# A change to a kernel

A Trainium2 kernel in Tile. Each change is traced through the code before it is run; then its result is given, and at the end why.

## The inputs

From the reference program:

~~~python
D_MODEL = 1024
BATCH = 1
SEQ = 512
DEPTH = 2
GRID_W = 64
CTX_LEN = 256
MIX_WIDTH = D_MODEL
RET_WIDTH = MIX_WIDTH // 2
POOL_WIDTH = MIX_WIDTH - RET_WIDTH
RET_HEADS = 4
RET_HEAD_DIM = RET_WIDTH // RET_HEADS
RET_CHUNK = 128
POOL_WINDOWS = (2, 4, 8, 16)
POOL_GROUPS = len(POOL_WINDOWS)
POOL_GROUP_DIM = POOL_WIDTH // POOL_GROUPS
IN_PROJ_WIDTH = 4 * RET_WIDTH + POOL_WIDTH
IN_PROJ_SPLITS = (RET_WIDTH, 2 * RET_WIDTH, 3 * RET_WIDTH, 4 * RET_WIDTH)
N_GROUPS = 4
EXPERTS_PER_GROUP = 8
N_EXPERTS = N_GROUPS * EXPERTS_PER_GROUP
TOP_K = 2
EXPERT_FF = D_MODEL // 2
MOE_BLOCK = 128
ROPE_BASE = 10000.0
NORM_EPS = 1e-6
kernel_name = "hybrid_retention_pool_hmoe_dit"
_drawn_inputs = setup_inputs
def setup_inputs(seed: int = 0) -> dict:
    key = jax.random.key(seed)
    ks = jax.random.split(key, 24)
    f32 = jnp.float32
    def nrm(k, shape, scale):
        return jax.random.normal(k, shape, f32) * scale
    gamma0 = 1.0 - 2.0 ** (-5.0 - np.arange(RET_HEADS, dtype=np.float32))
    logit0 = jnp.asarray(np.log(gamma0 / (1.0 - gamma0)), f32)
    return {
        "x": nrm(ks[0], (BATCH, SEQ, D_MODEL), 1.0),
        "c": nrm(ks[1], (BATCH, D_MODEL), 1.0),
        "ctx": nrm(ks[2], (BATCH, CTX_LEN, D_MODEL), 1.0),
        "c_ctx": nrm(ks[3], (D_MODEL,), 1.0),
        "ada_w": nrm(ks[4], (DEPTH, D_MODEL, 6 * D_MODEL), 0.5 * D_MODEL ** -0.5),
        "ada_b": nrm(ks[5], (DEPTH, 6 * D_MODEL), 0.02),
        "norm1_g": 1.0 + nrm(ks[6], (DEPTH, D_MODEL), 0.1),
        "w_in": nrm(ks[7], (DEPTH, D_MODEL, IN_PROJ_WIDTH), D_MODEL ** -0.5),
        "decay_fwd": logit0[None, :] + nrm(ks[8], (DEPTH, RET_HEADS), 0.05),
        "decay_bwd": logit0[None, :] + nrm(ks[9], (DEPTH, RET_HEADS), 0.05),
        "pool_w": nrm(ks[10], (DEPTH, POOL_GROUPS, POOL_GROUP_DIM, POOL_GROUP_DIM), POOL_GROUP_DIM ** -0.5),
        "pool_scale": 1.0 + nrm(ks[11], (DEPTH, POOL_WIDTH), 0.1),
        "w_out": nrm(ks[12], (DEPTH, MIX_WIDTH, D_MODEL), MIX_WIDTH ** -0.5),
        "norm2_g": 1.0 + nrm(ks[13], (DEPTH, D_MODEL), 0.1),
        "router_g_w": nrm(ks[14], (DEPTH, D_MODEL, N_GROUPS), D_MODEL ** -0.5),
        "router_g_b": nrm(ks[15], (DEPTH, N_GROUPS), 0.01),
        "router_e_w": nrm(ks[16], (DEPTH, D_MODEL, N_EXPERTS), D_MODEL ** -0.5),
        "router_e_b": nrm(ks[17], (DEPTH, N_EXPERTS), 0.01),
        "exp_w_gate": nrm(ks[18], (DEPTH, N_EXPERTS, D_MODEL, EXPERT_FF), D_MODEL ** -0.5),
        "exp_w_up": nrm(ks[19], (DEPTH, N_EXPERTS, D_MODEL, EXPERT_FF), D_MODEL ** -0.5),
        "exp_w_down": nrm(ks[20], (DEPTH, N_EXPERTS, EXPERT_FF, D_MODEL), EXPERT_FF ** -0.5),
        "final_norm_g": 1.0 + nrm(ks[21], (D_MODEL,), 0.1),
    }
def setup_inputs(seed=0):
    import zlib
    import numpy as np
    out = dict(_drawn_inputs(seed))
    spreads = {}
    factors = {'router_g_b': 32.017, 'router_e_b': 6.64}
    for name, (base, spread) in spreads.items():
        noise = np.random.default_rng([zlib.crc32(name.encode()), seed]).standard_normal(out[name].shape)
        drawn = base * np.exp(spread * noise) if base else spread * noise
        out[name] = __import__('jax').numpy.asarray(drawn.astype(out[name].dtype))
    for name, factor in factors.items():
        out[name] = (out[name] * factor).astype(out[name].dtype)
    return out
~~~

## The kernel

This version passes the check below. Parts that the changes do not touch are left out, as marked.

~~~python
import math
from contextlib import ExitStack
import concourse.bass as bass
import concourse.tile as tile
from concourse import mybir
from concourse._compat import with_exitstack
F32 = mybir.dt.float32
F16 = mybir.dt.float16
BF16 = mybir.dt.bfloat16
I32 = mybir.dt.int32
U32 = mybir.dt.uint32
AF = mybir.ActivationFunctionType
# ... lines 13 to 15 left out
D = 1024
NLAT = 512
NCTX = 256
DEPTH = 2
H = 4
KC = 8
NE = 32
FF = 512
CAP = 96
WS = 64.0
IWS = 1.0 / WS
VS = 1024.0
EPS = 1e-6
KSC = 128.0 ** -0.5
WINS = (2, 4, 8, 16)
# ... lines 31 to 37 stand in the diff
@with_exitstack
def kernel_body(ctx: ExitStack, tc: tile.TileContext, a: dict, out: bass.AP):
    nc = tc.nc
    pc = ctx.enter_context(tc.tile_pool(name="const", bufs=1))
    pg = ctx.enter_context(tc.tile_pool(name="g", bufs=NG))
    prw = ctx.enter_context(tc.tile_pool(name="r", bufs=NR))
    pw = ctx.enter_context(tc.tile_pool(name="w", bufs=10))
    ps_ = ctx.enter_context(tc.tile_pool(name="s", bufs=6))
    pp = ctx.enter_context(tc.tile_pool(name="p", bufs=8, space=bass.MemoryType.PSUM))
    pd = ctx.enter_context(tc.tile_pool(name="d", bufs=1, space=bass.MemoryType.DRAM))
    ctx.enter_context(tc.manual_schedule())
    def G(shape, dt, name):
        return pg.tile(shape, dt, name=name, tag="G")
    def R(shape, dt, name):
        return prw.tile(shape, dt, name=name, tag="R")
    def W(shape, dt, name="wt"):
        return pw.tile(shape, dt, name=name, tag="W")
    def S(shape, dt=F32, name="st"):
        return ps_.tile(shape, dt, name=name, tag="S")
    def P(shape, name="pt"):
        return pp.tile(shape, F32, name=name, tag="P")
    V, A, Q, T = nc.vector, nc.scalar, nc.gpsimd, nc.tensor
    modr = [pd.tile([4, 2, D], F32, name=f"modr{l}") for l in range(DEPTH)]
    xs = [pd.tile([6 * 128, D], F32, name=f"xs{l}") for l in range(DEPTH)]
# ... lines 62 to 66 left out
    def mod_item(l, sec, q):
        return ("mod", l, sec, q), a["ada_w"][l, :, sec * D:(sec + 1) * D].rearrange(
            "(p c) f -> p c f", c=KC)[:, 2 * q:2 * q + 2, :], [128, 2, D]
    def win_item(l, g, hf):
        return ("win", l, g, hf), a["w_in"][l, g, hf * 512:(hf + 1) * 512, :].rearrange(
# ... lines 72 to 85 left out
    ada_plan = [[[] for _ in range(20)]]
    for n in ADA_PE:
        ada_plan[0][n].append(pk.pop(0))
    for n in ADA_DVE:
        ada_plan[0][n].append(mk.pop(0))
    assert not pk and not mk
    mk = [(1, s, q) for s in range(2, 6) for q in range(4)]
    ada_plan.append([[mod_item(*mk[n - 4])] if n > 3 else [] for n in range(20)])
    for l in range(DEPTH):
        if l:
            items += [win_item(l, g, hf) for g in (4, 0) for hf in range(2)]
        else:
            for n in (0, 1, "w0", 2, 3, "w1", 4, 5, 6, 7):
                items.append(win_item(0, 4, int(n[1])) if isinstance(n, str) else ada_item(0, 0, n))
        for n in range(20):
            mi, sub = divmod(n, 4)
            if sub < 2 and l <= mi < 4:
                items.append(win_item(l, MATS[mi + 1], sub))
            if mi == 4 and sub >= 2:
                items.append(wout_item(l, 0, sub - 2))
            items += ada_plan[l][n]
        items += [wout_item(l, 1, 0), wout_item(l, 1, 1)]
        ex = [exp_item(l, e, m, hf) for e in range(NE) for m in range(3) for hf in range(2)]
        items += ex[:2]
        items += ex[2:]
    st = {"nl": 0, "ng": 0, "depth": 4}
    raws = {}
    def pump():
        while st["nl"] < len(items) and st["nl"] - st["ng"] < st["depth"]:
            key, src, shape = items[st["nl"]]
# ... lines 116 to 118 left out
            st["nl"] += 1
    def get(*key):
        assert items[st["ng"]][0] == key, (items[st["ng"]][0], key)
        if key not in raws:
            st["depth"] = max(st["depth"], 1)
            pump()
        t = raws.pop(key)
        st["ng"] += 1
        return t
    cf = pc.tile([128, a["cf"].shape[1]], F32, name="cf")
    cvt = pc.tile([128, 80], F32, name="cv")
# ... lines 130 to 132 left out
    sel = pc.tile([128, KC, 32], F32, name="sel")
# ... lines 134 to 138 left out
    xt = []
    for j in range(2):
        t = G([128, 2, D], F32, "x")
        nc.sync.dma_start(out=t, in_=x_src[j * 256:(j + 1) * 256, :].rearrange("(t p) d -> p t d", p=128))
        xt.append(t)
    nc.sync.dma_start(out=cf[:, 0:CF0], in_=a["cf"][:, 0:CF0])
    st["depth"] = 5
# ... lines 146 to 152 left out
    ident = cslice(128)
# ... lines 154 to 165 left out
    par = pc.tile([128, a["par"].shape[1]], F32, name="par")
    rw = par[:, 0:2 * KC * 36].rearrange("p (l c n) -> p l c n", l=2, c=KC)
    rb = par[:, 576:576 + 72].rearrange("p (l n) -> p l n", l=2)
    psc = par[:, 648:656].rearrange("p (l g) -> p l g", l=2)
    V.memset(sel, 0.0)
    A.activation(sel[:, :, 0:2], cv, AF.Silu)
    ones_c = pc.tile([128, 1], F32, name="ones_c")
    V.memset(ones_c, 1.0 / 128.0)
    mhalf = pc.tile([128, 8], F32, name="mhalf")
    V.memset(mhalf, -0.5)
    ones32 = pc.tile([128, 32], F32, name="ones32")
    V.memset(ones32, 1.0)
# ... lines 178 to 183 stand in the diff
    dneg = pc.tile([128, 128], F32, name="dneg")
    lg = pc.tile([128, 16], F32, name="lg")
    nlg = pc.tile([128, 16], F32, name="nlg")
    lg128 = pc.tile([128, 16], F32, name="lg128")
    cdec = pc.tile([128, 16], F32, name="cdec")
    kdec = pc.tile([128, 16], F32, name="kdec")
    def decay_tables():
        lgx = pc.tile([128, 4, 16], F32, name="lgx")
        u, z, z2, acc = (lgx[:, i, :] for i in range(4))
        V.tensor_scalar(u, dec, -1.0, None, op0=ALU.mult)
        V.tensor_tensor(u, u, dec, op=ALU.max)
        A.activation(u, u, AF.Exp, scale=-1.0)
        V.tensor_scalar(z, u, 2.0, None, op0=ALU.add)
        V.reciprocal(z, z)
        V.tensor_tensor(z, z, u, op=ALU.mult)
        V.tensor_tensor(z2, z, z, op=ALU.mult)
# ... lines 200 to 205 left out
        V.tensor_tensor(acc, acc, z, op=ALU.mult)
        V.tensor_scalar(lg, dec, 0.0, None, op0=ALU.min)
        V.scalar_tensor_tensor(lg, acc, -2.0, lg, op0=ALU.mult, op1=ALU.add)
        V.tensor_scalar(nlg, lg, -1.0, None, op0=ALU.mult)
        V.tensor_scalar(lg128, lg, 128.0, None, op0=ALU.mult)
        A.activation(cdec, lg128, AF.Exp)
        for j in range(4):
            V.tensor_scalar(kdec[:, 4 * j:4 * j + 4], lg[:, 4 * j:4 * j + 4], pcol[:, j % 2:j % 2 + 1], None, op0=ALU.mult)
        A.activation(kdec, kdec, AF.Exp)
    abT = [pc.tile([128, 16, 2], F32, name=f"abT{l}") for l in range(DEPTH)]
    adaps = {}
    ada_late = []
    def ada_chunk(l, s, c):
        first, last = (c % 2 == 0, c % 2 == 1) if s == 0 else (c == 0, c == KC - 1)
        if first:
            adaps[l, s] = P([128, 512], "adap")
        pt = adaps[l, s]
        raw = get("ada", l, s, c)
        for j in range(4):
# ... lines 225 to 228 left out
            T.matmul(pt[32 * j:32 * j + 32, :], lhsT=lhs, rhs=rhs, start=first, stop=last)
# ... lines 230 to 233 left out
        bt = W([128, 512], F32, "adab")
        if s == 0:
            V.tensor_copy(bt, pt)
            ada_late.append((l, c // 2, bt))
            return
        nc.sync.dma_start(out=bt, in_=a["adab1"])
        V.tensor_tensor(bt, pt, bt, op=ALU.add)
# ... lines 241 to 245 left out
    def mod_chunk(l, sec, q):
        nv = 2 if l == 0 or sec < 2 else 1
        raw = get("mod", l, sec, q)
        if q == 0:
            accs[l, sec] = R([128, nv, D], F32, "acc")
        if q == 2 and sec >= 2:
            bt = W([128, 512], F32, "adab")
            nc.sync.dma_start(out=bt[0:64 * nv], in_=a["adab"][l, sec - 2, 0:64 * nv])
            gt = None
            if sec == 4:
                gt = W([128, 512], F32, "adag")
# ... lines 257 to 267 left out
        if q == 3:
            mod_done.append((l, sec, nv))
    mod_done = []
    def mod_sums(keep=0):
        while len(mod_done) > keep:
            l, sec, nv = mod_done.pop(0)
            acc = accs.pop((l, sec))
            if sec < 2:
                pt = P([128, KC, 2], "abp")
                for m in range(KC):
                    for v in range(2):
                        T.matmul(pt[:, m, v:v + 1], lhsT=acc[:, v, m * 128:(m + 1) * 128], rhs=ones32[:, 0:1],
                                 start=True, stop=True)
                o = abT[l].rearrange("p (s m) v -> p s m v", s=2)[:, sec]
                V.tensor_tensor(o, pt, adac[:, l, sec].unsqueeze(2).to_broadcast([128, KC, 2]), op=ALU.add)
                if sec:
                    V.scalar_tensor_tensor(o, o, 1.0, adac[:, l, 2].unsqueeze(2).to_broadcast([128, KC, 2]),
# ... lines 285 to 287 left out
            bt, gt = adabg.pop((l, sec))
            pt = P([128, 512], "adap")
            for j in range(2 * nv):
                T.matmul(pt[32 * j:32 * j + 32, :], lhsT=ones32, rhs=acc[:, j // 2, (j % 2) * 512:(j % 2 + 1) * 512],
                         start=True, stop=True)
            V.tensor_tensor(bt[0:np_], pt[0:np_], bt[0:np_], op=ALU.add)
# ... lines 294 to 297 left out
            for j in range(2 * nv):
                nc.sync.dma_start(out=modr[l][sec - 2, j // 2, (j % 2) * 512:(j % 2 + 1) * 512].unsqueeze(0),
                                  in_=bt[32 * j:32 * j + 1, :])
    def ada_columns():
        while ada_late:
            l, q, bt = ada_late.pop(0)
            tp = P([128, 2, 2, 2], "abp")
            for m in range(4):
                T.matmul(tp[:, m // 2, m % 2, :], lhsT=bt[:, m * 128:(m + 1) * 128], rhs=colsel, start=True, stop=True)
            o = abT[l].rearrange("p (s q m) v -> p s q m v", s=2, q=4)[:, :, q]
            ad = adac[:, l].rearrange("p k (q m) -> p k q m", q=4)
            for sec in range(2):
                V.tensor_tensor(o[:, sec], tp[:, sec], ad[:, sec, q].unsqueeze(2).to_broadcast([128, 2, 2]), op=ALU.add)
            V.scalar_tensor_tensor(o[:, 1], o[:, 1], 1.0, ad[:, 2, q].unsqueeze(2).to_broadcast([128, 2, 2]),
                                   op0=ALU.add, op1=ALU.mult)
    def mod_rows(l, sec, nv=2, tmp_=True):
        t = (R if tmp_ else G)([128, nv, D], F32, "modrow")
        nc.scalar.dma_start(out=t, in_=modr[l][sec, 0:nv].unsqueeze(0).to_broadcast([128, nv, D]))
        return t
    rwa = pc.tile([128, 2, KC, 36], F32, name="rwa")
    rba = pc.tile([128, 2, 36], F32, name="rba")
    def rms(xin, eng=None):
        sq = W([128, D], BF16, "sqj")
        ss = S([128, 1], F32, "ss")
        A.activation(sq, xin, AF.Square, accum_out=ss)
        (eng or V).tensor_scalar(ss, ss, 1.0 / D, EPS, op0=ALU.mult, op1=ALU.add)
        Q.tensor_tensor(ss, ss, mhalf[:, 0:1], op=ALU.pow)
        return ss
    def conv_half(t, hi, lo):
        A.activation(hi, t, AF.Copy, scale=WS)
        V.scalar_tensor_tensor(lo, t, WS, hi, op0=ALU.mult, op1=ALU.subtract)
    convs = {}
    def conv_w(kind, l, g, hf):
        if hf == 0:
            convs[kind, l, g] = (G([128, KC, 512], F16, "whi"), G([128, KC, 512], F16, "wlo"))
        hi, lo = convs[kind, l, g]
        t = get(kind, l, g, hf)
        conv_half(t, hi[:, 4 * hf:4 * hf + 4, :], lo[:, 4 * hf:4 * hf + 4, :])
        pump()
    def mm3(o, lh, ll, rh, rl, first, last):
        T.matmul(o, lhsT=lh, rhs=rh, start=first, stop=False)
        T.matmul(o, lhsT=lh, rhs=rl, start=False, stop=False)
        T.matmul(o, lhsT=ll, rhs=rh, start=False, stop=last)
    def split(hi, lo, src, eng=None):
        A.activation(hi, src, AF.Copy)
        (eng or V).tensor_tensor(lo, src, hi, op=ALU.subtract)
    SEGS = ((0, 0, 4), (1, 4, 2))
    def x_transpose(xtiles, v, chunks, dst):
        nt = SEGS[v][2]
        pts = [P([128, 512], "xT") for _ in chunks]
        for i in range(nt):
            for pt, c in zip(pts, chunks):
                T.transpose(pt[:, i * 128:(i + 1) * 128],
                            xtiles[i // 2][:, i % 2, c * 128:(c + 1) * 128], ident)
        for pt, c in zip(pts, chunks):
            A.copy(dst[c // 4][:, c % 4, :nt * 128] if v == 0 else dst[0][:, c, :], pt[:, :nt * 128])
    def alloc_hT():
        return (G([128, KC, 512], F16, "hTh"), G([128, KC, 512], F16, "hTl"), G([128, 2, KC, 256], F16, "hTc"))
    mod_pend = []
    def mod_flush(keep=0):
        while len(mod_pend) > keep:
            lo, tmp, hi, eng = mod_pend.pop(0)
            eng.tensor_tensor(lo, tmp, hi, op=ALU.subtract)
    def modulate(l, hT, src, v, c, in_sbuf):
# ... lines 362 to 365 left out
        hi = hTh[:, c, :] if v == 0 else hTc[:, 0, c, :]
        lo = hTl[:, c, :] if v == 0 else hTc[:, 1, c, :]
        if in_sbuf:
            V.tensor_scalar(src, src, sc, sh, op0=ALU.mult, op1=ALU.add)
            A.activation(hi, src, AF.Copy)
            tmp = src
        else:
            tmp = W([128, 512], F32, "hmod")[:, :n]
            V.tensor_scalar(tmp, src, sc, sh, op0=ALU.mult, op1=ALU.add)
            A.activation(hi, src, AF.Identity, scale=sc, bias=sh)
        mod_pend.append((lo, tmp, hi, Q if c % 2 else V))
        mod_flush(2)
    def x_transpose_mod(l, xtiles, hT, v, chunks=range(KC)):
        nt = SEGS[v][2]
        gs_ = 4 if v == 0 else 2
        for c0 in chunks[::gs_]:
            pts = [P([128, 512], "xT") for _ in range(gs_)]
            for i in range(nt):
                for c in range(c0, c0 + gs_):
                    T.transpose(pts[c - c0][:, i * 128:(i + 1) * 128],
                                xtiles[i // 2][:, i % 2, c * 128:(c + 1) * 128], ident)
# ... lines 387 to 389 left out
    def norm_in_place(xtiles, eng=None):
        late = None
        for i in range(2 * len(xtiles)):
            xx = xtiles[i // 2][:, i % 2, :]
            ss = rms(xx, eng)
            if late:
                (eng or V).tensor_scalar(late[0], late[0], late[1], None, op0=ALU.mult)
            late = xx, ss
        (eng or V).tensor_scalar(late[0], late[0], late[1], None, op0=ALU.mult)
    def proj_T(hT, wt, col, do_ctx=True, do_lat=True):
        hTh, hTl, hTc = hT
        hi, lo = wt
        sl = slice(col * 128, (col + 1) * 128)
        pl = pcx = None
        if do_lat:
            pl = P([128, 512], "pjl")
            for c in range(KC):
                mm3(pl, hi[:, c, sl], lo[:, c, sl], hTh[:, c, :], hTl[:, c, :], c == 0, c == KC - 1)
        if do_ctx:
            pcx = P([128, 512], "pjc")[:, 0:256]
            for c in range(KC):
                mm3(pcx, hi[:, c, sl], lo[:, c, sl], hTc[:, 0, c, :], hTc[:, 1, c, :], c == 0, c == KC - 1)
        return pl, pcx
    def pool_lat(hT, wt, pls, chunks, groups=range(4)):
        hi, lo = wt
        for c in chunks:
            for g in groups:
                sl = slice(g * 128, (g + 1) * 128)
                mm3(pls[g], hi[:, c, sl], lo[:, c, sl], hT[0][:, c, :], hT[1][:, c, :], c == 0, c == KC - 1)
    def proj_v(hT, wt, vt):
        hTh, hTl, hTc = hT
        hi, lo = wt
        sl = slice(256, 384)
        for t0, nt in ((0, 4), (4, 2)):
            pv = P([128, 4, 128], "pjv")
            for i in range(nt):
                for c in range(KC):
# ... lines 427 to 430 left out
                    mm3(pv[:, i, :], ah, al, hi[:, c, sl], lo[:, c, sl], c == 0, c == KC - 1)
            A.activation(vt[:, t0:t0 + nt, :], pv[:, 0:nt, :], AF.Copy, scale=IWS)
    def rope_out(pl, pcx, dst, sc):
        if pl is not None:
            sw = W([128, 512], F32, "sw")
            for b in range(4):
                A.activation(sw[32 * (b ^ 1):32 * (b ^ 1) + 32, :], pl[32 * b:32 * b + 32, :], AF.Copy, scale=sc)
            V.scalar_tensor_tensor(dst[:, 0:512], pl, sc, cosT, op0=ALU.mult, op1=ALU.mult)
            Q.tensor_tensor(sw, sw, sinT, op=ALU.mult)
            Q.tensor_tensor(dst[:, 0:512], dst[:, 0:512], sw, op=ALU.add)
        if pcx is not None:
            A.activation(dst[:, 512:768], pcx, AF.Copy, scale=sc)
# ... lines 443 to 456 left out
        A.activation(qf, iot, AF.Exp, scale=lg[:, kf:kf + 1], bias=lg[:, kf:kf + 1])
        A.activation(qb, iot, AF.Exp, scale=nlg[:, kb:kb + 1], bias=lg128[:, kb:kb + 1])
        V.tensor_tensor(dm, dm, ident, op=ALU.add)
        return t
    def ret_k(job):
# ... lines 462 to 464 left out
        for t0, nt in ((0, 4), (4, 2)):
# ... lines 466 to 468 left out
            sl, n = slice(t0 * 128, (t0 + nt) * 128), nt * 128
# ... lines 470 to 482 left out
        add = [(pA[:, 2], pA[:, 3])] + [(pB[:, i], pC[:, i]) for i in range(3)]
# ... lines 484 to 488 left out
    def ret_scores(job):
# ... lines 490 to 492 left out
        for t0, nt in job["segs"]:
            pst = P([128, 4, 128], "pS")
            for i in range(nt):
                sl = slice((t0 + i) * 128, (t0 + i + 1) * 128)
# ... lines 497 to 500 left out
        for d, t0, nt in ((0, 0, 4), (1, 0, 4), (0, 5, 1), (1, 4, 1)):
            if t0 >= 4 and len(job["segs"]) < 2:
                continue
            sl = slice(t0 * 128, (t0 + nt) * 128)
            Q.tensor_tensor(r3(rt1[:, d, sl]), r3(qt[:, sl]), dtb[:, 1 + d:2 + d].to_broadcast([128, nt, 128]),
                            op=ALU.mult)
    def ret_o(job):
        vt, gt, rt1, sg_ = job["vt"], job["gt"], job["rt1"], job["st"]
        job["sq"], job["og"] = [], []
        for (t0, nt), sw in zip(job["segs"], job["sw"]):
            po = P([128, 512], "po")
            for i in range(nt):
                t = t0 + i
                sl = slice(t * 128, (t + 1) * 128)
# ... lines 515 to 529 left out
    def ret_mean(job):
        job["rs"] = []
        pm = P([128, 512], "pm")
        for (t0, nt), sq in zip(job["segs"], job["sq"]):
# ... lines 534 to 536 left out
        nt = sum(n for _, n in job["segs"])
# ... lines 538 to 541 left out
    def ret_out(job):
        rs = job["rs"]
        for (t0, nt), og in zip(job["segs"], job["og"]):
# ... lines 545 to 549 left out
            hi, lo = mix_dst(job["mix"], job["h"], t0 * 128, n)
            split(hi, lo, og[:, :n], Q)
    def pool_front(l, g, pl, pcx):
        w = WINS[g]
        nt = 808 if pcx is not None else 528
        pb = G([128, 2, 808], F32, "pb")
# ... lines 556 to 564 left out
        for o, n, src, _ in streams:
# ... lines 566 to 576 left out
        for o, n, _, t0 in streams:
# ... lines 578 to 585 left out
    def pool_mm(pf, mix, pwt):
        l, g, cur, streams = pf
        for o, n, _, t0 in streams:
# ... lines 589 to 592 left out
            hi, lo = mix_dst(mix, 4 + g, t0, n)
            split(hi, lo, tmp[:, :n], Q)
    def mixer(l, hT, ctx_out, pls):
# ... lines 596 to 610 left out
        wt = convs.pop(("win", l, 4))
# ... lines 612 to 633 left out
        for h in range(H):
            wt = convs.pop(("win", l, h))
# ... lines 636 to 670 left out
    def out_and_route(l, mix, job, nt):
# ... lines 672 to 674 left out
        rt = Route(l, nt)
        h2 = []
# ... lines 677 to 680 left out
        XS = {}
        def y_mm(i, n, chunks, last):
            hi, lo = wts[n]
# ... lines 684 to 694 left out
        def load_x(j):
            xx = G([128, 2, D], F32, "xr")
# ... lines 697 to 700 left out
        def resid(i, n, eng):
            v = 0 if i < 4 else 1
            pyt = pys.pop((i, n))[0]
            xx = XS[i // 2][:, i % 2, :]
# ... lines 705 to 707 left out
        def norm2(i, last):
            v = 0 if i < 4 else 1
            xx = XS[i // 2][:, i % 2, :]
            ss = ssx[i]
# ... lines 712 to 714 left out
            for n in range(2):
                sl = slice(n * 512, (n + 1) * 512)
# ... lines 717 to 725 left out
                hi, lo = ht[:, 0, i % 2, sl], ht[:, 1, i % 2, sl]
# ... lines 727 to 730 left out
        def square(i):
            xx = XS[i // 2][:, i % 2, :]
            ssx[i] = rms(xx)
            nc.scalar.dma_start(out=xs[l][i * 128:(i + 1) * 128, :], in_=xx)
        def rt_tr(i, qs):
            for q in qs:
                pt = P([128, 4, 128], "h2p")
# ... lines 738 to 765 left out
        def router_cols():
            n = 2 * nv * KC
            pt = P([128, 512], "rcp")
# ... lines 769 to 772 left out
        def router_prep():
            ab = rcol[0]
            pb = P([128, 512], "rcb")
            for v in range(nv):
# ... lines 777 to 780 left out
                V.tensor_tensor(rba[:, v], pb[:, v * 36:(v + 1) * 36], rb[:, l, :], op=ALU.add)
        def load_rows(v):
            if v == 0:
                rows.append(R([128, nv, D], F32, "modrow"))
                nc.scalar.dma_start(out=rows[0], in_=modr[l][0, 0:nv].unsqueeze(0).to_broadcast([128, nv, D]))
            t = R([128, 2, D], F32, "modrow")
            (nc.sync if v else nc.scalar).dma_start(out=t, in_=modr[l][1:3, v].unsqueeze(0).to_broadcast([128, 2, D]))
            rows.append(t)
# ... lines 789 to 799 left out
        conv_w("wout", l, 1, 0)
        y_mm(1, 0, pools, False)
        router_cols()
        conv_w("wout", l, 1, 1)
        load_x(1)
        wts.append(convs.pop(("wout", l, 1)))
        ret_out(job)
        y_mm(0, 1, heads + pools, False)
        st["depth"] = NR - 2
        conv_e(l, 0, 0, 0)
        router_prep()
        for i in range(nt):
# ... lines 812 to 818 left out
            resid(i, 0, V if lastt else Q)
# ... lines 820 to 828 left out
            elif i:
                rt_mm(i - 1, lastt)
                if not lastt:
                    rt.choose(i - 1)
# ... lines 833 to 838 left out
            if i == 1:
                rt_mm(0)
                rt.choose(0)
            resid(i, 1, V)
            if lastt:
                rt_tr(i, (1,))
                rt_logits(i - 1)
                rt.choose(i - 1)
                break
# ... lines 848 to 854 left out
        st["depth"] = NR
# ... lines 856 to 859 left out
        rt.positions(0, i)
        rt_logits(i)
        pe = W([128, nt, CAP], F16, "pe")
        rt.choose(i, [lambda j=j: make_sel(pe, rt.posm[:, :, 0:1], (j,), V) for j in range(i)])
        g0 = gather_first(h2, pe, nt, range(2))
        new_conv(l, 0, 2)
        low = norm2(i, True)
        rt.positions(i, nt)
        make_sel(pe, rt.posm[:, :, 0:1], (i,), V)
        low()
        g0 += gather_first(h2, pe, nt, range(2, 4))
        conv_lo(lows.pop())
        conv_lo(conv_hi(l, 0, 2, 1))
        return h2, rt, (pe, g0)
    class Route:
        def __init__(self, l, nt):
            self.nt = nt
            self.tmp = G([128, nt, 232], F32, "rtmp")
            self.L = self.tmp[:, :, 0:40]
            V.memset(self.L[:, :, 36:40], -1e30)
            self.ix = W([128, nt, 16], U32, "rix")
            self.oh = W([128, nt, 32], F16, "roh")
            self.v4 = pc.tile([128, nt, 32, 4], F16, name=f"rv{l}", tag="rv")
            self.posm = pc.tile([128, nt, 32], F32, name=f"rp{l}", tag="rp")
            self.ov = pc.tile([128, 6, 32], F32, name=f"ov{l}", tag="ov")
            self.novi = pc.tile([1, 1], I32, name=f"nov{l}")
        def choose(self, i, between=()):
# ... lines 887 to 890 left out
            def gap():
                if between:
                    between.pop(0)()
# ... lines 894 to 909 left out
        def positions(self, i0, i1):
            nt, oh = i1 - i0, self.oh
            pos = P([128, 512], "pos")[:, 0:nt * 32].rearrange("p (t e) -> p t e", e=32)
            for i in range(i0, i1):
                for j in range(i + 1):
                    T.matmul(pos[:, i - i0, :], lhsT=(tri16 if j == i else ones16), rhs=oh[:, j, :],
                             start=(j == 0), stop=(j == i))
            V.scalar_tensor_tensor(self.posm[:, i0:i1], pos, 1.0, oh[:, i0:i1], op0=ALU.add, op1=ALU.mult)
        def values(self):
            nt, tmp, oh, v4 = self.nt, self.tmp, self.oh, self.v4
            g0, o1, o2, tv = tmp[:, :, 56:60], tmp[:, :, 120:152], tmp[:, :, 152:184], tmp[:, :, 184:216]
            gs, w1, w2, ex = (tmp[:, :, 220 + i] for i in range(4))
            def bc(x, n=32):
                return x.unsqueeze(2).to_broadcast([128, nt, n])
            V.tensor_tensor(g0, self.L[:, :, 32:36], bc(tmp[:, :, 40], 4), op=ALU.subtract)
            V.tensor_tensor(ex, tmp[:, :, 49], tmp[:, :, 48], op=ALU.subtract)
            A.activation(g0, g0, AF.Exp)
            A.activation(ex, ex, AF.Exp)
            V.tensor_tensor(o2, oh, o1, op=ALU.subtract)
            V.tensor_tensor(v4[:, :, :, 0], oh, bc(tokv[:, 0:nt]), op=ALU.mult)
            V.tensor_reduce(gs, g0, axis=AX.X, op=ALU.add)
            V.tensor_scalar(w1, ex, 1.0, None, op0=ALU.add)
            V.reciprocal(gs, gs)
            V.reciprocal(w1, w1)
            V.tensor_tensor(w1, w1, gs, op=ALU.mult)
# ... lines 935 to 939 left out
            for q in range(1, 4):
                V.tensor_copy(v4[:, :, :, q], tv)
                if q < 3:
                    V.tensor_tensor(tv, tv, v4[:, :, :, q], op=ALU.subtract)
        def overflow(self):
            nt = self.nt
            cnt = P([128, 512], "cnt")[:, 0:32]
            for j in range(nt):
                T.matmul(cnt, lhsT=ones16, rhs=self.oh[:, j, :], start=(j == 0), stop=(j == nt - 1))
# ... lines 949 to 963 left out
    def make_sel(dst, posb, tiles, eng=None):
        for i in tiles:
            (eng or Q).tensor_scalar(dst[:, i, :], iot1, posb[:, i, :], None, op0=ALU.is_equal)
    def gather_mm(h2, pe, nt, tiles, pts):
        for k, pt in pts:
            q, r = divmod(k, 2)
            for m in range(4):
                c = 4 * q + m
                for i in tiles:
                    T.matmul(pt[:, m, :], lhsT=h2[i // 2][:, r, i % 2, c * 128:(c + 1) * 128],
                             rhs=pe[:, i, :], start=False, stop=(i == nt - 1 and m == 3))
    def gather_first(h2, pe, nt, ks):
        pts = [(k, P([128, 4, CAP], "pgx")) for k in ks]
        for _, pt in pts:
            T.matmul(pt.rearrange("p m n -> p (m n)"), lhsT=zero16[0:1, 0:128], rhs=zero16[0:1, 0:4 * CAP],
                     start=True, stop=False)
        gather_mm(h2, pe, nt, range(nt - 1), pts)
        return pts
    def gather_last(h2, pe, nt, pts):
        gather_mm(h2, pe, nt, (nt - 1,), pts)
        xh = W([128, KC, CAP], F16, "xh")
        xl = W([128, KC, CAP], F16, "xl")
        for k, pt in pts:
            A.copy((xl if k % 2 else xh)[:, 4 * (k // 2):4 * (k // 2) + 4, :], pt)
        return xh, xl
    def gather(h2, pe, nt):
        xh = W([128, KC, CAP], F16, "xh")
        xl = W([128, KC, CAP], F16, "xl")
        for q in range(2):
            for r, dst in ((0, xh), (1, xl)):
                pt = P([128, 4, CAP], "pgx")
                for m in range(4):
                    c = 4 * q + m
                    for i in range(nt):
                        T.matmul(pt[:, m, :], lhsT=h2[i // 2][:, r, i % 2, c * 128:(c + 1) * 128],
                                 rhs=pe[:, i, :], start=(i == 0), stop=(i == nt - 1))
                if r == 0:
                    A.copy(dst[:, 4 * q:4 * q + 4, :], pt)
                else:
                    V.tensor_copy(dst[:, 4 * q:4 * q + 4, :], pt)
        return xh, xl
    def slot_vals(pe, v4e, nt):
        pv = P([128, 512], "psv")
        for i in range(nt):
            T.matmul(pv[0:CAP, 0:4], lhsT=pe[:, i, :], rhs=v4e(i), start=(i == 0), stop=(i == nt - 1))
        sv = S([128, 8], F32, "sv")
        si = S([128, 1], I32, "si")
        V.tensor_copy(sv[0:CAP, 0:1], pv[0:CAP, 0:1])
        V.tensor_reduce(sv[0:CAP, 1:2], pv[0:CAP, 1:4], axis=AX.X, op=ALU.add)
        V.tensor_scalar(sv[0:CAP, 1:2], sv[0:CAP, 1:2], IWS / VS, None, op0=ALU.mult)
        V.tensor_scalar(sv[0:CAP, 2:3], sv[0:CAP, 0:1], 0.5, 8192.0, op0=ALU.is_lt, op1=ALU.mult)
        V.scalar_tensor_tensor(si[0:CAP], sv[0:CAP, 0:1], -1.0, sv[0:CAP, 2:3], op0=ALU.add, op1=ALU.add)
        if nt > 4:
            V.tensor_scalar(sv[0:CAP, 4:5], sv[0:CAP, 0:1], NLAT + 0.5, None, op0=ALU.is_lt)
            V.tensor_scalar(sv[0:CAP, 5:6], sv[0:CAP, 0:1], NLAT + 0.5, None, op0=ALU.is_gt)
        return sv, si
    def gate_up(w, xe, out_ps):
        hi, lo = w
        xh, xl = xe
        for f in range(4):
            sl = slice(f * 128, (f + 1) * 128)
            for c in range(KC):
                mm3(out_ps[:, f, :], hi[:, c, sl], lo[:, c, sl], xh[:, c, :], xl[:, c, :], c == 0, c == KC - 1)
    def act_gate(pg_):
        sg = W([128, 4, CAP], F32, "sg")
        A.activation(sg, pg_, AF.Silu, scale=IWS)
        return sg
    def act_up(pu, sg):
        V.scalar_tensor_tensor(sg, pu, IWS, sg, op0=ALU.mult, op1=ALU.mult)
        at = W([128, 2, 4, CAP], F16, "at")
        A.copy(at[:, 0], sg)
        V.tensor_tensor(at[:, 1], sg, at[:, 0], op=ALU.subtract)
        return at
    def down(w, at, sv, yt):
        hi, lo = w
        for n in range(2):
            pt = P([128, 512], "pdn")
            for f in range(4):
                mm3(pt[0:CAP, :], at[:, 0, f, :], at[:, 1, f, :], hi[:, f, n * 512:(n + 1) * 512],
                    lo[:, f, n * 512:(n + 1) * 512], f == 0, f == 3)
            A.activation(yt[0:CAP, n * 512:(n + 1) * 512], pt[0:CAP, :], AF.Copy, scale=sv[0:CAP, 1:2])
    def gate_rows(yg, sv, g2r, nv):
        if nv == 1:
            return [g2r[0:CAP, 0, n * 512:(n + 1) * 512] for n in range(2)]
        gs = []
        for n in range(2):
            sl = slice(n * 512, (n + 1) * 512)
            gn = yg[0:CAP, 1, sl]
            gc = W([128, 512], F32, "gc")[0:CAP, :]
            Q.tensor_tensor(gn, g2r[0:CAP, 0, sl], sv[0:CAP, 4:5].to_broadcast([CAP, 512]), op=ALU.mult)
            Q.tensor_tensor(gc, g2r[0:CAP, 1, sl], sv[0:CAP, 5:6].to_broadcast([CAP, 512]), op=ALU.mult)
            Q.tensor_tensor(gn, gn, gc, op=ALU.add)
            gs.append(gn)
        return gs
    def scatter(l, yg, si, gs, eng):
        yt = yg[:, 0, :]
# ... lines 1060 to 1068 stand in the diff
        convs[l, e, m] = (G(shp, F16, "whi"), G(shp, F16, "wlo"))
    def conv_e(l, e, m, hf):
        if hf == 0:
            new_conv(l, e, m)
        hi, lo = convs[l, e, m]
        t = get("exp", l, e, m, hf)
        k_ = 4 if m < 2 else 2
        conv_half(t, hi[:, k_ * hf:k_ * hf + k_, :], lo[:, k_ * hf:k_ * hf + k_, :])
        pump()
    def conv_hi(l, e, m, hf):
        k_ = 4 if m < 2 else 2
        sl = slice(k_ * hf, k_ * hf + k_)
        hi, lo = convs[l, e, m]
        t = get("exp", l, e, m, hf)
        A.activation(hi[:, sl, :], t, AF.Copy, scale=WS)
        return lo[:, sl, :], t, hi[:, sl, :]
    def conv_lo(low):
        lo, t, hi = low
        V.scalar_tensor_tensor(lo, t, WS, hi, op0=ALU.mult, op1=ALU.subtract)
        pump()
    def moe(l, h2, rt, pe0, nt, post_load=None):
        nv = 2 if nt > 4 else 1
        posm, v4 = rt.posm, rt.v4
        pes = {}
        def prep(e):
            pe = W([128, nt, CAP], F16, "pe")
            make_sel(pe, posm[:, :, e:e + 1], range(nt))
            pes[e] = pe
        def front_x(e):
            return gather(h2, pes[e], nt)
        def front_v(e):
            pe = pes.pop(e)
            return slot_vals(pe, lambda i: v4[:, i, e, :], nt)
        def overflow_blocks():
            _, vals = nc.values_load_multi_w_load_instructions(
                rt.novi[0:1, 0:1], engines=mybir.ALL_ENGINES, min_val=0, max_val=16)
            nov = vals[0]
            bc = pc.tile([128, 6], F32, name=f"bc{l}")
            eix = pc.tile([1, 1], I32, name=f"eix{l}")
            V.memset(bc[:, 0:1], -1.0)
            with tc.If(nov > 0):
                with tc.For_i(0, nov) as _i:
                    V.tensor_scalar(bc[:, 0:1], bc[:, 0:1], 1.0, None, op0=ALU.add)
                    cmp, eq = rt.ov[:, 3], rt.ov[:, 4]
                    V.tensor_scalar(cmp, rt.cum, bc[:, 0:1], None, op0=ALU.is_le)
                    V.tensor_reduce(bc[:, 1:2], cmp, axis=AX.X, op=ALU.add)
                    V.tensor_tensor(cmp, cmp, rt.nb, op=ALU.mult)
                    V.tensor_reduce(bc[:, 2:3], cmp, axis=AX.X, op=ALU.add)
                    V.tensor_tensor(bc[:, 3:4], bc[:, 0:1], bc[:, 2:3], op=ALU.subtract)
                    V.tensor_scalar(bc[:, 3:4], bc[:, 3:4], 1.0, float(CAP), op0=ALU.add, op1=ALU.mult)
                    V.tensor_scalar(eq, iot32, bc[:, 1:2], None, op0=ALU.is_equal)
                    V.tensor_copy(eix, bc[0:1, 1:2])
                    _, ev = nc.values_load_multi_w_load_instructions(
# ... lines 1122 to 1136 stand in the diff
                    make_sel(pe, pb, range(nt))
                    xe = gather(h2, pe, nt)
                    sv, si = slot_vals(pe, lambda i: vb[:, i, :], nt)
                    rawb = R([128, 2048], F32, "raw")
                    wb = [G([128, 4096], F16, n) for n in ("whi", "wlo")]
                    def weights(m):
                        hi, lo = (w.rearrange("p (c n) -> p c n", c=KC if m < 2 else 4) for w in wb)
                        nm = ("exp_w_gate", "exp_w_up", "exp_w_down")[m]
                        rr, k_ = (512, 4) if m < 2 else (256, 2)
                        for hf in range(2):
                            raw = rawb.rearrange("p (c n) -> p c n", c=k_)
                            nc.sync.dma_start(out=raw, in_=a[nm][l, bass.ds(ev, 1), hf * rr:(hf + 1) * rr, :].rearrange(
                                "a (c p) f -> p (a c) f", p=128))
                            conv_half(raw, hi[:, k_ * hf:k_ * hf + k_, :], lo[:, k_ * hf:k_ * hf + k_, :])
                        return hi, lo
                    pgt = P([128, 4, CAP], "pgate")
                    gate_up(weights(0), xe, pgt)
                    sg = act_gate(pgt)
                    put = P([128, 4, CAP], "pup")
                    gate_up(weights(1), xe, put)
                    at = act_up(put, sg)
                    wd = weights(2)
                    yg = G([128, 2, D], F32, "ye")
# ... lines 1160 to 1165 stand in the diff
        rt.values()
        g2r = mod_rows(l, 3, nv, False)
        sv = None
# ... lines 1169 to 1175 stand in the diff
                gs = gate_rows(yg, sv, g2r, nv)
            pgt = P([128, 4, CAP], "pgate")
            gate_up(convs.pop((l, e, 0)), xe, pgt)
            sg = act_gate(pgt)
            if nx:
                conv_e(l, e + 1, 0, 0)
                if not early:
                    conv_e(l, e + 1, 0, 1)
            put = P([128, 4, CAP], "pup")
            gate_up(convs.pop((l, e, 1)), xe, put)
            at = act_up(put, sg)
            if sv is None:
                sv, si = front_v(e)
                rt.overflow()
# ... lines 1190 to 1219 stand in the diff
    dtabs = decay_tables()
    next(dtabs)
# ... lines 1222 to 1227 stand in the diff
    x_transpose(xt, 0, range(4), xT)
    hT = alloc_hT()
    def quarter(q):
        for c in (2 * q, 2 * q + 1):
            ada_chunk(0, 0, c)
    def columns(q):
        ada_columns()
        for c in (2 * q, 2 * q + 1):
            modulate(0, hT, xT[c // 4][:, c % 4, :], 0, c, True)
    next(dtabs, None)
    quarter(0)
    wt = convs["win", 0, 4] = (G([128, KC, 512], F16, "whi"), G([128, KC, 512], F16, "wlo"))
    raw = get("win", 0, 4, 0)
    A.activation(wt[0][:, 0:2, :], raw[:, 0:2, :], AF.Copy, scale=WS)
    columns(0)
    V.scalar_tensor_tensor(wt[1][:, 0:2, :], raw[:, 0:2, :], WS, wt[0][:, 0:2, :], op0=ALU.mult, op1=ALU.subtract)
    mod_flush()
    conv_half(raw[:, 2:4, :], wt[0][:, 2:4, :], wt[1][:, 2:4, :])
    pump()
    pls = [P([128, 512], "pjl") for _ in range(4)]
    xc = G([128, 2, D], F32, "x")
    nc.sync.dma_start(out=xc, in_=c_src.rearrange("(t p) d -> p t d", p=128))
    xTc = G([128, KC, 256], F32, "xTc")
    for q in range(1, 4):
        pool_lat(hT, wt, pls, (2 * q - 2,))
        if q < 3:
            x_transpose(xt, 0, (2 * q + 2, 2 * q + 3), xT)
# ... lines 1255 to 1260 left out
        if q == 2:
            st["depth"] = 5
        pool_lat(hT, wt, pls, (2 * q - 1,), (0, 1))
        columns(q)
        mod_flush()
        pool_lat(hT, wt, pls, (2 * q - 1,), (2, 3))
        if q == 1:
            conv_w("win", 0, 4, 1)
        if q == 2:
            norm_in_place([xc])
        if q == 3:
            x_transpose([xc], 1, range(6, KC), [xTc])
    nc.sync.dma_start(out=par, in_=a["par"])
    nc.sync.dma_start(out=cf[:, CF0:], in_=a["cf"][:, CF0:])
    for c in (KC - 2, KC - 1):
        pool_lat(hT, wt, pls, (c,))
        for k in range(4 * (c - 6), 4 * (c - 6) + 4):
            modulate(0, hT, xTc[:, k, :], 1, k, True)
    mod_flush()
# ... lines 1280 to 1293 stand in the diff
    norm_in_place(xt[2:])
    pls = [P([128, 512], "pjl") for _ in range(4)]
    for hf in range(2):
        conv_w("win", 1, 0, hf)
    pool_lat(hT, convs["win", 1, 4], pls, range(4))
    for c in range(4, KC):
        pool_lat(hT, convs["win", 1, 4], pls, (c,))
        x_transpose_mod(1, xt[2:], hT, 1, range(2 * c - 8, 2 * c - 6))
    st["depth"] = 4
    mix, job = mixer(1, hT, False, pls)
    h2, rt, pe0 = out_and_route(1, mix, job, 4)
# ... lines 1305 to 1321 stand in the diff
    ident = np.eye(128, dtype=f)
    inv = (f(10000.0) ** (-np.arange(32, dtype=f) / f(32))).astype(f)
    t = np.arange(512)
    rows, cols = (t // 64).astype(f), (t % 64).astype(f)
    blk, j = p // 32, p % 32
    pos = np.where((blk < 2)[:, None], rows[None, :], cols[None, :]).astype(f)
    ang = (pos * inv[j][:, None]).astype(f)
    cos, sin = np.cos(ang).astype(f), np.sin(ang).astype(f)
    sin = sin * np.where(blk % 2 == 0, f(-1), f(1))[:, None]
    edge = np.ones((4, 16), f)
    for g, w in enumerate(WINS):
# ... lines 1333 to 1348 left out
    return np.concatenate([ident, edge, iot, iot32, iotg, tokv, colsel, pcol, dt, cos, sin], axis=1).astype(f)
def _arrays(inputs):
# ... lines 1351 to 1361 left out
    w = g["w_in"].reshape(DEPTH, D, 5, 4, 128)
    heads = w[:, :, 0:4].transpose(0, 3, 1, 2, 4).reshape(DEPTH, 4, D, 512)
    pool = w[:, :, 4].reshape(DEPTH, 1, D, 512)
# ... lines 1365 to 1379 left out
    o["fng"] = g["final_norm_g"]
    return o
def kernel(**inputs):
# ... lines 1383 to 1390 left out
    o = nc.dram_tensor("out_0_dram", (1, NLAT, D), F32, kind="ExternalOutput").ap()
# ... lines 1392 to 1395 left out
~~~

## The check

Each version is built for the chip and then run in the instruction-level simulator with its race detector on. The run must end, and the outputs must be finite and agree with the reference within bounds. A version can fail by a data race, a semaphore race, a deadlock, NaN or inf, wrong values, a read of memory that it has not written, or a refusal by the build. The simulator fills memory that was never written with NaN and refuses most reads of bytes that still belong to an earlier tile. Tile gives a tile its slot at its first write; tiles of one tag take their slots in the order in which the code first writes them, while other ready work may be reordered; a deadlock over slots is found when the kernel is built.

## Change 1, to the kernel above

~~~diff
--- before.py
+++ after.py
@@ -31,7 +31,6 @@
 NG = 14
 NR = 7
 EARLY_UP = (28, 30)
-OVF = 8
 CF0 = 522
 ADA_PE = [0, 1, 2, 3, 4, 4, 6, 6, 8, 8, 10, 12, 12, 14, 16, 18]
 ADA_DVE = [5, 7, 9, 11, 13, 15, 17, 18]
@@ -178,6 +177,7 @@
     ones16 = pc.tile([128, 128], F16, name="ones16")
     V.memset(ones16, 1.0)
     tri16 = pc.tile([128, 128], F16, name="tri16")
+    ident16 = pc.tile([128, 128], F16, name="ident16")
     zero16 = pc.tile([1, 4 * CAP], F16, name="zero16")
     V.memset(zero16, 0.0)
     dpos = pc.tile([128, 128], F32, name="dpos")
@@ -1060,9 +1060,11 @@
         for n in range(2):
             yn = yt[0:CAP, n * 512:(n + 1) * 512]
             eng.tensor_tensor(yn, yn, gs[n], op=ALU.mult)
+        scatter_rows(l, yg, si)
+    def scatter_rows(l, yg, si):
         Q.indirect_dma_start(
             out=xs[l], out_offset=bass.IndirectOffsetOnAxis(ap=si[0:CAP, :1], axis=0),
-            in_=yt[0:CAP, :], in_offset=None, bounds_check=6 * 128 - 1, oob_is_err=False,
+            in_=yg[0:CAP, 0, :], in_offset=None, bounds_check=6 * 128 - 1, oob_is_err=False,
             compute_op=ALU.add)
     def new_conv(l, e, m):
         shp = [128, KC, 512] if m < 2 else [128, 4, 1024]
@@ -1122,15 +1124,15 @@
                         eix[0:1, 0:1], engines=[ET.SP], min_val=0, max_val=NE - 1)
                     ev = ev[0]
                     eqb = eq.unsqueeze(1).to_broadcast([128, nt, 32])
-                    pm = W([128, nt, 32], F32, "pm2")
+                    wt = W([128, 512], F32, "pm2")
+                    pm = wt[:, 0:nt * 32].rearrange("p (t e) -> p t e", e=32)
+                    pb, vf = wt[:, 256:256 + nt].unsqueeze(2), wt[:, 264:264 + nt]
                     V.tensor_tensor(pm, posm, eqb, op=ALU.mult)
-                    pb = W([128, nt, 1], F32, "pb2")
                     V.tensor_reduce(pb[:, :, 0], pm, axis=AX.X, op=ALU.add)
                     V.tensor_scalar(pb[:, :, 0], pb[:, :, 0], bc[:, 3:4], None, op0=ALU.subtract)
                     vb = W([128, nt, 4], F16, "vb2")
                     for q in range(4):
                         V.tensor_tensor(pm, v4[:, :, :, q], eqb, op=ALU.mult)
-                        vf = W([128, nt], F32, "vf2")
                         V.tensor_reduce(vf, pm, axis=AX.X, op=ALU.add)
                         V.tensor_copy(vb[:, :, q], vf)
                     pe = W([128, nt, CAP], F16, "pe")
@@ -1160,6 +1162,41 @@
                     gs = gate_rows(yg, sv, g2r, nv)
                     down(wd, at, sv, yg[:, 0, :])
                     scatter(l, yg, si, gs, V)
+                load_latent()
+        xl = []
+        def load_latent():
+            for i in range(4):
+                nc.sync.dma_start(out=xl[i // 2][:, i % 2, :], in_=xs[l][i * 128:(i + 1) * 128, :])
+        def sel_transposed(pe):
+            pt = P([128, 512], "pst")
+            for i in range(4):
+                T.matmul(pt[0:CAP, i * 128:(i + 1) * 128], lhsT=pe[:, i, :], rhs=ident16, start=True, stop=True)
+            t = W([128, 512], F16, "selT")
+            A.copy(t[0:CAP], pt[0:CAP])
+            return t
+        def last_down(w, at):
+            hi, lo = w
+            yh = G([128, 2, D], F16, "yh")
+            for n in range(2):
+                pt = P([128, 512], "pdn")
+                sl = slice(n * 512, (n + 1) * 512)
+                for f in range(4):
+                    mm3(pt[0:CAP, :], at[:, 0, f, :], at[:, 1, f, :], hi[:, f, sl], lo[:, f, sl], f == 0, f == 3)
+                yn = yg[0:CAP, 0, sl]
+                V.scalar_tensor_tensor(yn, pt[0:CAP, :], sv[0:CAP, 1:2], gs[n], op0=ALU.mult, op1=ALU.mult)
+                A.activation(yh[0:CAP, 0, sl], yn, AF.Copy)
+                (V if n else Q).tensor_tensor(yh[0:CAP, 1, sl], yn, yh[0:CAP, 0, sl], op=ALU.subtract)
+            return yh
+        def add_last(selT, yh):
+            for i in range(4):
+                for n in range(2):
+                    sl = slice(n * 512, (n + 1) * 512)
+                    pt = P([128, 512], "pcm")
+                    for r in range(2):
+                        T.matmul(pt, lhsT=selT[0:CAP, i * 128:(i + 1) * 128], rhs=yh[0:CAP, r, sl],
+                                 start=(r == 0), stop=(r == 1))
+                    xx = xl[i // 2][:, i % 2, sl]
+                    V.tensor_tensor(xx, pt, xx, op=ALU.add)
         st["depth"] = NR
         pes[0], g0 = pe0
         xe = gather_last(h2, pes[0], nt, g0)
@@ -1169,7 +1206,9 @@
         for e in range(NE):
             nx = e + 1 < NE
             early = e >= EARLY_UP[l]
-            if nx and e != OVF:
+            if e == NE - 2:
+                st["depth"] = NR - 1
+            if nx:
                 prep(e + 1)
             yg = G([128, 2, D], F32, "ye")
             if sv is not None:
@@ -1190,30 +1229,34 @@
                 gs = gate_rows(yg, sv, g2r, nv)
             if nx:
                 conv_e(l, e + 1, *((0, 1) if early else (1, 0)))
-                if e != OVF:
-                    xe = front_x(e + 1)
+                xe = front_x(e + 1)
                 if early:
                     conv_e(l, e + 1, 1, 0)
                 conv_e(l, e + 1, 1, 1)
-            elif l == 0:
-                st["depth"] = 4
-                conv_w("win", 1, 4, 0)
-                conv_w("win", 1, 4, 1)
             else:
-                post_load()
+                overflow_blocks()
+                if l == 0:
+                    st["depth"] = 4
+                    conv_w("win", 1, 4, 0)
+                    conv_w("win", 1, 4, 1)
+                yh = last_down(convs.pop((l, e, 2)), at)
+                if l == 0:
+                    scatter_rows(l, yg, si)
+                add_last(selT, yh)
+                break
             down(convs.pop((l, e, 2)), at, sv, yg[:, 0, :])
-            scatter(l, yg, si, gs, Q if nx else V)
-            if e == OVF - 2:
-                st["depth"] = NR - 1
-            if e == OVF:
-                overflow_blocks()
-                st["depth"] = NR
-                prep(e + 1)
-                xe = front_x(e + 1)
+            scatter(l, yg, si, gs, Q)
+            if e == NE - 2:
+                xl += [G([128, 2, D], F32, "xl") for _ in range(2)]
+                load_latent()
+                selT = sel_transposed(pes[e + 1])
+                if post_load:
+                    post_load()
             if nx:
                 sv, si = front_v(e + 1)
                 conv_e(l, e + 1, 2, 0)
                 conv_e(l, e + 1, 2, 1)
+        return xl
     iot1 = pc.tile([128, CAP], F16, name="iot1")
     st["depth"] = NR
     pump()
@@ -1222,6 +1265,7 @@
     norm_in_place(xt)
     V.tensor_scalar(iot1, iot[:, 0:CAP], 1.0, None, op0=ALU.add)
     V.tensor_scalar(tri16, dtab, 0.0, None, op0=ALU.is_gt)
+    V.tensor_copy(ident16, ident)
     V.tensor_scalar(dpos, dtab, 0.0, None, op0=ALU.max)
     V.tensor_scalar(dneg, dtab, -1.0, 0.0, op0=ALU.mult, op1=ALU.max)
     xT = [G([128, 4, 512], F32, "xTl") for _ in range(2)]
@@ -1280,14 +1324,9 @@
     st["depth"] = 4
     mix, job = mixer(0, hT, True, pls)
     h2, rt, pe0 = out_and_route(0, mix, job, 6)
-    moe(0, h2, rt, pe0, 6)
-    xt = []
-    for j in range(3):
-        t = G([128, 2, D], F32, "x")
-        for i2 in range(2):
-            i = 2 * j + i2
-            (nc.scalar if i2 else nc.sync).dma_start(out=t[:, i2, :], in_=xs[0][i * 128:(i + 1) * 128, :])
-        xt.append(t)
+    xt = moe(0, h2, rt, pe0, 6)
+    xt.append(G([128, 2, D], F32, "x"))
+    nc.sync.dma_start(out=xt[2], in_=xs[0][512:768, :].rearrange("(t p) d -> p t d", p=128))
     norm_in_place(xt[:2])
     hT = alloc_hT()
     x_transpose_mod(1, xt[:2], hT, 0)
@@ -1305,17 +1344,17 @@
     fg = []
     def load_fg():
         fg.append(G([128, D], F32, "fg"))
-        nc.scalar.dma_start(out=fg[0], in_=a["fng"].unsqueeze(0).to_broadcast([128, D]))
-    moe(1, h2, rt, pe0, 4, load_fg)
-    xf = []
-    for i in range(4):
-        xx = G([128, D], F32, "xf")
-        (nc.scalar if i % 2 else nc.sync).dma_start(out=xx, in_=xs[1][i * 128:(i + 1) * 128, :])
-        xf.append(xx)
-    for i, xx in enumerate(xf):
-        ss = rms(xx)
-        V.scalar_tensor_tensor(xx, xx, ss, fg[0], op0=ALU.mult, op1=ALU.mult)
-        nc.sync.dma_start(out=out[0, i * 128:(i + 1) * 128, :], in_=xx)
+        nc.sync.dma_start(out=fg[0], in_=a["fng"].unsqueeze(0).to_broadcast([128, D]))
+    xl = moe(1, h2, rt, pe0, 4, load_fg)
+    late = None
+    for i in range(5):
+        if i < 4:
+            xx = xl[i // 2][:, i % 2, :]
+            ss = rms(xx)
+        if late:
+            V.scalar_tensor_tensor(late[0], late[0], late[1], fg[0], op0=ALU.mult, op1=ALU.mult)
+            nc.sync.dma_start(out=out[0, (i - 1) * 128:i * 128, :], in_=late[0])
+        late = xx, ss
 def _constants(np):
     f = np.float32
     p = np.arange(128)
~~~

### Trace

1. The hunks in diff order.
- `OVF` goes.
- Const tile `ident16` (128 × 2 = 256 B per partition) arrives.
- `scatter` splits, and `scatter_rows` issues the indirect accumulate.
- In the overflow block `pm`, `pb` and `vf` share one W tile, and a `load_latent()` is added inside the If.
- `load_latent`, `sel_transposed`, `last_down` and `add_last` are new (tags G, W, P; DRAM `xs[l]`).
- The depth change moves to e = 30. Overflow moves from after e = 8 to e = 31. Expert 31 is combined by matmul.
- `ident16` is written beside `tri16`.
- Layer 1 takes `xt` from `moe`, and the final norm takes `xl`.

2. Who writes `ident16` before `sel_transposed`? `V.tensor_copy(ident16, ident)` stands in the prologue, after `norm_in_place(xt)`. `ident = cslice(128)` is the head of `cf`, within the 522 columns loaded by the first `cf` DMA. All 128 × 128 elements are written, long before e = 30. The tile dependency orders V before T.

3. Is `selT` right? `prep(31)` runs at e = 30 because `nx` holds, and `front_v(31)` pops `pes[31]` only after `sel_transposed(pes[e + 1])`. Each matmul has lhsT [128, 96] F16 and rhs [128, 128] F16, and writes pt[0:96, 128i..128i+127]. Four blocks make 512 fp32, one bank. Each has start=True, which clears bits in the whole bank, but every block is a single finished matmul, and the Trainium skill's PSUM page says only bits are cleared, not data. The 0/1 values are exact in F16, and rows 0:96 are both the written and the read rows.

4. Is the final combine complete and not doubled? `load_latent` at e = 30 follows `scatter(l, yg, si, gs, Q)` of expert 30, so `xl` holds experts 0..30. If overflow ran, its scatters add to `xs`, and `load_latent()` after the For, inside the If, reloads all four row tiles. Then `add_last` adds expert 31: out[token] = Σ over 96 slots of selT × (hi + lo). Tile i of `pe` covers rows 128i.., the same rows as `xl[i // 2][:, i % 2]`. In layer 0 `scatter_rows` also adds expert 31 to `xs[0]`, after the reads into `xl`; so the DRAM copy and the context rows get it once, and `xl` gets it once. Layer 1 has no context rows and needs no scatter.

5. Do empty slots put NaN into the product? Their `pe` column is zero, so xe is 0, silu(0) × 0 = 0, pt = 0 and sv[:, 1] = 0; gs is finite. yn is 0. `yh` is written on 0:96 for both r and both n before `add_last` reads it.

6. Do the scaled values agree? The old path was pt × sv[:, 1], then × gs. The new line is `V.scalar_tensor_tensor(yn, pt, sv, gs[n])` with both mult: the same product. One input is PSUM, the other SBUF, which the Vector engine allows. For nv = 2, gs lies in yg[:, 1] and yn in yg[:, 0]; there is no overlap. The F16 hi/lo pair keeps about 22 bits. Q subtracts only SBUF operands.

7. Names in closures: `last_down` reads `yg`, `sv`, `gs` of `moe` at e = 31. Inside `overflow_blocks` those names are assigned locally, so the outer ones survive, as does `at`. `xl += [...]` extends the list that `load_latent` sees. `scatter` still has its `yt`, and `scatter_rows` uses `yg[0:CAP, 0, :]`, the same bytes.

8. Can tag G (14 slots) lock up? Layer 0 at e = 30 after the scatter: h2 3 (if one G tile per pair, its allocation not being printed), g2r 1, conv31 m0 and m1 4, xl 2 make 10; conv31 m2 makes 12; yg31 makes 13. Layer 1: h2 2, g2r 1, conv31 6, xl 2, fg 1, yg 1 make 13. In the overflow m0 and m1 are already used: 9 + wb 2 + ye 1 = 12. Afterwards, in layer 0, h2 and g2r are free, and win 2 plus yh 1 fit. `rtmp` has its last printed use in `rt.values()`, before the loop over e; even counted, it gives 14.

9. Tag R (7 slots): `rawb` needs one. At e = 30 depth becomes 6; the six items of expert 31 are fetched by `get` before e = 31, and `pump` refills only while nl − ng < 6. At most 6 raws are held at the overflow, so the seventh slot is free. In layer 1 the list has run out. Depth falls to 4 for the win conversion only after that.

10. Tags W, S and P: in the overflow W holds selT, outer at, pm2, vb2, pe, xh and xl, 7 of 10; later sg, at and gc replace dead ones. S holds two sv and two si of 6. `add_last` takes one bank at a time. The merged W tile is 2048 B: columns 0..191, 256..261 and 264..269 are disjoint at nt = 6. `pb` stays valid until `make_sel`.

11. Does any queue wait on itself? Sync's `load_latent` waits for scatter 30, which waits on `down` of expert 30; its weights were converted before. Expert 31's raws were requested earlier or come behind the load. No wait points forward. Each `xs[l]` is one tile, so reads and accumulates on it are ordered by completion semaphores, including the later context load `xs[0][512:768]`.

12. Space: G 114688, R 57344 and W 20480 make 192512 B. The printed const tiles and S, padded to 32 B, come to about 19.7 KB (cf 6208, par at least 2624, rwa 2304, rv 1536, ov 768 and others). That sum is about 212,300 B before the change, just under the roughly 208 KiB the skill's SBUF page calls usable, and const tiles may stand in left-out lines. The growth is 256 B; the margin cannot be formed, and a refusal remains possible.

13. Final loop: trips i = 1..4 write rows (i − 1) × 128 from `late`; trip 4 outputs tile 3. `fg` is loaded by `post_load` at e = 30. Layer 1's `xt[2]` is written whole by one DMA.

14. Weighing: no step leaves a certain fault. The riskiest access is `xl`, loaded at e = 30 and added to at the end while overflow may change `xs`; the `load_latent()` inside the If closes it. What stays open is the 256 B against an unknown SBUF margin. The forecast is that the version should pass, with a build refusal as the next likeliest outcome.

Verdict before the run: it passes the check (chance of passing: 77 in 100).

### Result

The version deadlocked.

~~~text
DeadlockException: Deadlock detected!
Tile pm2_16394 (needed by I-16362, BassTileConditionalBlock from kernel.py::1111) is waiting for a slot of tag 'W' of pool 'w' (bufs=10); only 2 of that tag's slots are held (by at_16342, selT_16108), but this control-flow block can't start until as many are free as its body uses.
If the tiles on a line above must be live at the same time, raise bufs= for their tag or give some of them another tag.
  line 1431, in kernel: with tile.TileContext(nc) as tc:
~~~

## Trying a fix

The message says that the control-flow block needs its W slots free before it starts, while `selT_16108` and `at_16342` hold 2 of 10. Its layer 0 body makes nine W tiles: `pm2`, `vb2`, `pe`, `xh`, `xl`, `sg`, `at`, and one `gc` in each of the two trips of `gate_rows`. Eight slots are free. Reuse after death inside the body evidently does not lower the demand. The change moved `overflow_blocks()` from after `scatter` to between `act_up` and `last_down`, with `selT` also live. Both outer tiles are needed afterwards, so with both kept in tag W at `bufs=10` the body must shrink to eight. The trips can share one `gc`, since each finishes with it before the next; this costs no space. Layer 1 returns early from `gate_rows` and uses seven.

~~~diff
--- before.py
+++ after.py
@@ -1047,8 +1047,8 @@
             return [g2r[0:CAP, 0, n * 512:(n + 1) * 512] for n in range(2)]
         gs = []
+        gc = W([128, 512], F32, "gc")[0:CAP, :]
         for n in range(2):
             sl = slice(n * 512, (n + 1) * 512)
             gn = yg[0:CAP, 1, sl]
-            gc = W([128, 512], F32, "gc")[0:CAP, :]
             Q.tensor_tensor(gn, g2r[0:CAP, 0, sl], sv[0:CAP, 4:5].to_broadcast([CAP, 512]), op=ALU.mult)
             Q.tensor_tensor(gc, g2r[0:CAP, 1, sl], sv[0:CAP, 5:6].to_broadcast([CAP, 512]), op=ALU.mult)
~~~

Layer 0 now needs eight W slots beside the two held, exactly ten; layer 1 needs seven. The second trip's write to `gc` waits for the first trip's add, an earlier instruction, so no cycle arises. Tags G, R and S leave room for the body. Tag P may need all eight banks, but no earlier bank must outlive the block. The count has no slack, and the SBUF total or a later fault may still show, yet passing is likelier. Chance of passing: 80 in 100.

The patched version passed the check.

The run confirms that eight W slots suffice for the block and that no second fault stood behind it; the patched version was not run on a chip. The patch cures the fault for the check and keeps the whole change. It gives up the second `gc`: in every layer 0 call the second trip's write waits for the first trip's add, on one queue anyway. By the count no slack remains, so one more W tile would bring the stop back.

## Why change 1 failed

Before the change the body made more W tiles, with `pb2` and four `vf2` besides: fourteen, more than the pool has, so the demand is likely capped at `bufs`. Its place protected it. `overflow_blocks()` ran after `down` and `scatter`, and `e != OVF` put off `prep(e + 1)` and `front_x(e + 1)`, so no printed W tile was live across it.

On a chip. The build stops while the instructions are being ordered, so no program exists and nothing reaches a chip.

The trace in hindsight. Step 10 went wrong. It counted seven W tiles correctly, then wrote "later sg, at and gc replace dead ones". That assumes that reusing slots released inside the body lowers the block's demand, as in straight-line code. Adding `sg`, `at` and two `gc` to the seven gives eleven against `bufs=10`. The step also named `gc` once, although the call stood inside `for n in range(2)`.

The code before the change pointed at this: the `e != OVF` conditions kept `prep` and `front_x` from holding W tiles over the block, and the change removes both.

Step 11's "No wait points forward" is false for the same reason: the block waits for slots that only later instructions release. Step 14's "no step leaves a certain fault" falls with it, since the slot count of tag W in step 10 hides a certain stop of the build.

Step 12's open worry about space did not come true: the patched version keeps `ident16` and passed the build.

To carry over. When a change moves a Tile `If` or loop block to a place where tiles that its body does not use live across it, add those held tiles to every tile of the same tag that the body uses, counting each trip of an inner Python loop, and compare the sum with `bufs`; slots released inside the body do not lower that sum.
